# A change to a kernel

A Trainium2 kernel in Tile. Each change is traced through the code before it is run; then its result is given, and at the end why.

## The inputs

From the reference program:

~~~python
D_MODEL = 1024
BATCH = 1
SEQ = 512
DEPTH = 2
DEC_BATCH = 8
DEC_SEQ = 1
PAST_LEN = 1024
PAGE_SIZE = 128
N_A_LAYERS = DEPTH // 2
N_B_LAYERS = DEPTH - N_A_LAYERS
HG_HEADS = 8
HG_DK = D_MODEL // HG_HEADS
HG_DV = D_MODEL // HG_HEADS
HG_CHUNK = 64
N_Q_HEADS = 16
N_KV_HEADS = 4
GROUP = N_Q_HEADS // N_KV_HEADS
HEAD_DIM = D_MODEL // N_Q_HEADS
WINDOW = 128
D_FF = 4 * D_MODEL
ROPE_THETA = 10000.0
EPS = 1e-6
ATTN_SCALE = 1.0 / math.sqrt(HEAD_DIM)
kernel_name = "yoco_hgrn2_swa_sink_decoder_step"
F32 = jnp.float32
_drawn_inputs = setup_inputs
def setup_inputs(seed: int = 0) -> dict:
    key = jax.random.key(seed)
    ks = jax.random.split(key, 32)
    n = lambda k, shape, s: jax.random.normal(k, shape, dtype=F32) * s
    D = D_MODEL
    return {
        "x_prompt": n(ks[0], (BATCH, SEQ, D), 1.0),
        "x_sample": n(ks[1], (DEC_BATCH, DEC_SEQ, D), 1.0),
        "c_prompt": n(ks[2], (BATCH, D), 1.0),
        "c_sample": n(ks[3], (DEC_BATCH, D), 1.0),
        "state_hgrn": n(ks[4], (N_A_LAYERS, DEC_BATCH, HG_HEADS, HG_DK, HG_DV), 0.3),
        "cache_k": n(ks[5], (DEC_BATCH, WINDOW, N_KV_HEADS, HEAD_DIM), 1.0),
        "cache_v": n(ks[6], (DEC_BATCH, WINDOW, N_KV_HEADS, HEAD_DIM), 1.0),
        "w_ada": n(ks[7], (DEPTH, D, 6 * D), 0.5 * D ** -0.5),
        "b_ada": n(ks[8], (DEPTH, 6 * D), 0.02),
        "norm1_g": 1.0 + n(ks[9], (DEPTH, D), 0.02),
        "norm2_g": 1.0 + n(ks[10], (DEPTH, D), 0.02),
        "hg_w_in": n(ks[11], (N_A_LAYERS, D, 4 * D), D ** -0.5),
        "hg_w_out": n(ks[12], (N_A_LAYERS, D, D), D ** -0.5),
        "hg_lower_bounds": n(ks[13], (N_A_LAYERS, D), 0.1),
        "hg_gn_g": 1.0 + n(ks[14], (N_A_LAYERS, HG_DV), 0.02),
        "kv_w_ada": n(ks[15], (D, 2 * D), 0.5 * D ** -0.5),
        "kv_b_ada": n(ks[16], (2 * D,), 0.02),
        "kv_norm_g": 1.0 + n(ks[17], (D,), 0.02),
        "w_kv": n(ks[18], (D, 2 * N_KV_HEADS * HEAD_DIM), D ** -0.5),
        "k_norm_g": 1.0 + n(ks[19], (HEAD_DIM,), 0.02),
        "w_q": n(ks[20], (N_B_LAYERS, D, N_Q_HEADS * HEAD_DIM), D ** -0.5),
        "q_norm_g": 1.0 + n(ks[21], (N_B_LAYERS, HEAD_DIM), 0.02),
        "sinks": n(ks[22], (N_B_LAYERS, N_Q_HEADS), 0.5),
        "w_o": n(ks[23], (N_B_LAYERS, N_Q_HEADS * HEAD_DIM, D), (N_Q_HEADS * HEAD_DIM) ** -0.5),
        "w_up": n(ks[24], (DEPTH, D, D_FF), D ** -0.5),
        "w_down": n(ks[25], (DEPTH, D_FF, D), D_FF ** -0.5),
    }
def setup_inputs(seed=0):
    import zlib
    import numpy as np
    out = dict(_drawn_inputs(seed))
    spreads = {}
    factors = {'norm1_g': 2.794,
     'norm2_g': 4.55,
     'hg_gn_g': 8.0,
     'kv_norm_g': 8.929,
     'k_norm_g': 7.855,
     'q_norm_g': 64.0,
     'sinks': 64.0,
     'kv_b_ada': 2.837}
    for name, (base, spread) in spreads.items():
        noise = np.random.default_rng([zlib.crc32(name.encode()), seed]).standard_normal(out[name].shape)
        drawn = base * np.exp(spread * noise) if base else spread * noise
        out[name] = __import__('jax').numpy.asarray(drawn.astype(out[name].dtype))
    for name, factor in factors.items():
        out[name] = (out[name] * factor).astype(out[name].dtype)
    return out
~~~

## The kernel

This version passes the check below. Parts that the changes do not touch are left out, as marked.

~~~python
from contextlib import ExitStack
import concourse.bass as bass
import concourse.tile as tile
from concourse import mybir
from concourse.masks import make_identity
from concourse._compat import with_exitstack
F32 = mybir.dt.float32
F32R = mybir.dt.float32r
U32 = mybir.dt.uint32
AF = mybir.ActivationFunctionType
ALU = mybir.AluOpType
AX = mybir.AxisListType
P = 128
D = 1024
KT = D // P
L = 512
NS = 8
T = L + NS
HEADS = 8
NB = L // P
FF = 4096
NQ, NKV, HD = 16, 4, 64
GROUP = NQ // NKV
EPS = 1e-6
LEVELS = (1, 2, 4, 8, 16)
WB = 3
TCARGS = dict(schedule_with_timeline_sim=True)
HALVES = ((0, 256), (256, 520))
SH1, SC1, G1, SH2, SC2, G2 = range(6)
KVSH, KVSC = 12, 13
def _ap(base, offset, dims):
    return bass.AP(base.tensor, base.offset + offset, [list(base.ap[0])] + [list(d) for d in dims])
@with_exitstack
def yoco_kernel(ctx: ExitStack, tc: tile.TileContext, I, O, dbg=None):
    nc = tc.nc
    pe, dve, act, pool, sp = nc.tensor, nc.vector, nc.scalar, nc.gpsimd, nc.sync
    def open_pool(stack, name, bufs=1, psum=False, side=None):
        if psum:
            return stack.enter_context(tc.tile_pool(name=name, bufs=bufs, space=bass.MemoryType.PSUM))
        return stack.enter_context(tc.tile_pool(name=name, bufs=bufs, side=side))
# ... lines 41 to 45 left out
    def bank(tag):
        return banks[tag].tile([P, 512], F32, name=f"ps_{tag}")
    def ps():
        return bank("c")
    def ps1():
        return bank("e")
    def dump(name, ap):
        if dbg is not None and name in dbg:
            sp.dma_start(out=dbg[name], in_=ap)
    ident = cst.tile([P, P], F32, name="ident")
    make_identity(nc, ident)
    ones = cst.tile([P, P], F32, name="ones")
    pool.memset(ones, 1.0)
    X = cst.tile([P, KT, T], F32, name="X")
    A = cst.tile([P, 2, KT, T], F32R, name="A")
    MOD = cst.tile([P, 14, KT, 9], F32, name="MOD")
    cT = cst.tile([P, 3, KT, 32], F32, name="cT")
    BT = cst.tile([P, 112], F32, name="BT")
    GT = cst.tile([P, 49], F32, name="GT")
    lbt = cst.tile([P, 2, KT], F32, name="lbt")
    acc = cst.tile([P, 5 * P], F32, name="acc")
    pool.memset(acc[:, T:], 0.0)
    pool.memset(cT, 0.0)
    snks = cst.tile([P, 2], F32, name="snks")
    pool.memset(snks, 0.0)
    expo = cst.tile([P, 8], F32, name="expo")
# ... lines 72 to 74 left out
    KVN = GT[:, 32:40]
    GN = GT[:, 48:49]
    def bc(ap, axis, n):
        a = ap.unsqueeze(axis)
        s = list(a.shape)
        s[axis] = n
        return a.broadcast_to(s)
    def ada_load(vec, half):
        if vec < 12:
            src = I["w_ada"][vec // 6, :, (vec % 6) * D + half * 512:(vec % 6) * D + half * 512 + 512]
        else:
            src = I["kv_w_ada"][:, (vec - 12) * D + half * 512:(vec - 12) * D + half * 512 + 512]
        src = src.rearrange("(r k p) f -> r p k f", p=P, k=4)
        for r in range(2):
            wt = adas["p"].tile([P, 4, 512], F32, name=adas.get("n", "adaw"))
            sp.dma_start(out=wt, in_=src[r])
            yield wt
    def ada(slices, wts=None, wait=False):
        acc_ps = bank("d" if wts else "e")
        n = len(slices)
        for i, (vec, half) in enumerate(slices):
            for r, wt in enumerate(wts or ada_load(vec, half)):
                for kk in range(4):
                    pe.matmul(acc_ps[32 * kk:32 * kk + 32, :], cT[:, i, 4 * r + kk, :], wt[:, kk, :],
                              start=(i == 0 and r == 0), stop=(i == n - 1 and r == 1))
            if i < n - 1 or wait:
                yield
        sb = acc[:, 0:512] if wts else tmp.tile([P, 512], F32, name="adasb", bufs=1, tag="dg")
        act.copy(sb, acc_ps)
        tp = ps1()
        for t in range(4):
            pe.transpose(out=tp[:, t * P:(t + 1) * P], in_=sb[:, t * P:(t + 1) * P], identity=ident)
        red = tmp.tile([P, 4, 27], F32, name="adared", bufs=1)[:, :, 0:9 * n]
        dve.tensor_reduce(red, tp.rearrange("p (t g j) -> p t j g", t=4, g=4)[:, :, 0:9 * n, :], axis=AX.X, op=ALU.add)
        for i, (vec, half) in enumerate(slices):
            ks = slice(half * 4, half * 4 + 4)
            b = BT[:, vec * 8 + half * 4:vec * 8 + half * 4 + 4]
            dst = MOD[:, vec, ks, :]
            dve.tensor_tensor(dst, red[:, :, 9 * i:9 * i + 9], bc(b, 2, 9), ALU.add)
            g = {SC1: N1[0], SC2: N2[0], 6 + SC1: N1[1], 6 + SC2: N2[1], KVSC: KVN}.get(vec)
            if g is not None:
                dve.scalar_tensor_tensor(dst, dst, 1.0, bc(g[:, ks], 2, 9), ALU.add, ALU.mult)
        yield
    def ada_steps(*vecs, wait=False):
        slices = [(v, h) for v in vecs for h in range(2)]
        return [it for i in range(0, len(slices), 3) for it in [ada(slices[i:i + 3], None, wait)] * (len(slices[i:i + 3]) + wait)]
    def square_acc(j, h):
        a, b = HALVES[h]
        if j == 0:
            act.activation(acc[:, a:b], X[:, 0, a:b], AF.Square)
        else:
            sq = tmp.tile([P, 264], F32, name="sq", tag="t")
            act.activation(sq[:, 0:b - a], X[:, j, a:b], AF.Square)
            dve.tensor_tensor(acc[:, a:b], acc[:, a:b], sq[:, 0:b - a], ALU.add)
    def rstd_bcast(h):
        a, b = HALVES[h]
        t0, nt = ((0, 2), (2, 3))[h]
        pm = ps()
        for t in range(nt):
            pe.matmul(pm[:, t:t + 1], acc[:, (t0 + t) * P:(t0 + t + 1) * P], ones[:, 0:1], start=True, stop=True)
        return rstd_from(pm[:, 0:nt], h)
    def rstd_from(sums, h):
        nt = sums.shape[1]
        a, b = HALVES[h]
        rs = tmp.tile([P, 2, 3], F32, name="rs", bufs=2)
        dve.tensor_scalar(rs[:, 0, 0:nt], sums, 1.0 / D, EPS, ALU.mult, ALU.add)
        pool.tensor_tensor(rs[:, 1, 0:nt], rs[:, 0, 0:nt], expo[:, 0:nt], ALU.pow)
        dg = tmp.tile([P, 4, P], F32, name="dg", bufs=1, tag="dg")
        dve.tensor_tensor(dg[:, 0:nt], bc(ident, 1, nt), bc(rs[:, 1, 0:nt], 2, P), ALU.mult)
        rb = ps()
        pe.matmul(rb[:, 0:b - a], ones, dg.rearrange("p a b -> p (a b)")[:, 0:b - a], start=True, stop=True)
        return rb[:, 0:b - a]
    def split_into(dst_hi, dst_lo, src, lo_eng=None):
        act.copy(dst_hi, src)
        (lo_eng or dve).tensor_tensor(dst_lo, src, dst_hi.bitcast(F32), ALU.subtract)
    def modulate(A, rb, h, va, vb, js=range(KT), pooled=True):
        a = HALVES[h][0]
        for j in js:
            t = tmp.tile([P, 264], F32, name="h0", tag="t")[:, 0:256]
            dve.scalar_tensor_tensor(t, X[:, j, a:a + 256], MOD[:, va, j, 8:9], rb[:, 0:256], ALU.mult, ALU.mult)
            hi, lo = A[:, 0, j, a:a + 256], A[:, 1, j, a:a + 256]
            if pooled and (h == 0 or j % 2):
                act.activation(t, t, AF.Identity, bias=MOD[:, vb, j, 8:9])
                split_into(hi, lo, t, pool)
            else:
                act.activation(hi, t, AF.Identity, bias=MOD[:, vb, j, 8:9])
                dve.scalar_tensor_tensor(lo, t, MOD[:, vb, j, 8:9], hi.bitcast(F32), ALU.add, ALU.subtract)
            if h and j == js[0]:
                ks = slice(js[0], js[-1] + 1)
                hs = tmp.tile([P, KT, NS], F32, name="hs", bufs=1)[:, ks]
                dve.tensor_tensor(hs, X[:, ks, L:T], MOD[:, va, ks, 0:NS], ALU.mult)
                dve.tensor_tensor(hs, hs, bc(rb[:, 256:264], 1, len(js)), ALU.mult)
                dve.tensor_tensor(hs, hs, MOD[:, vb, ks, 0:NS], ALU.add)
                split_into(A[:, 0, ks, L:T], A[:, 1, ks, L:T], hs)
    def norm_modulate(h, va, vb):
        modulate(A, rstd_bcast(h), h, va, vb)
    def load_w(src, raw=None):
        nk, cols = src.shape[0] // P, src.shape[1]
        raw = (wp.tile([P, 2048], F32, name="wraw") if raw is None else raw)[:, 0:nk * cols].rearrange("p (k f) -> p k f", k=nk)
        sp.dma_start(out=raw, in_=src.rearrange("(k p) f -> p k f", p=P))
        return raw
    def split_w(raw, lo_eng=None, w=None):
        nk, cols = raw.shape[1], raw.shape[2]
        if w is None:
            w = wp.tile([P, 2, 1024], F32R, name="wsp", bufs=WB)[:, :, 0:nk * cols]
        w = w.rearrange("p s (k f) -> p s k f", k=nk)
        split_into(w[:, 0], w[:, 1], raw, lo_eng)
        return w
    def mm_half(w, A, h, k0=0):
        a, b = HALVES[h]
        nk = w.shape[2]
        m = bank("ab"[h])
        for k in range(nk):
            for wi, ai in ((0, 0), (0, 1), (1, 0)):
                pe.matmul(m[:, 0:b - a], w[:, wi, k, :], A[:, ai, k0 + k, a:b],
                          start=(k == 0 and wi == 0 and ai == 0), stop=(k == nk - 1 and wi == 1))
        return m[:, 0:b - a]
    def residual(m, j, h, vg):
        a = HALVES[h][0]
        xv = X[:, j, a:a + 256]
        dve.scalar_tensor_tensor(xv, m[:, 0:256], MOD[:, vg, j, 8:9], xv, ALU.mult, ALU.add)
        if h:
            t = tmp.tile([P, NS], F32, name="xst")
            dve.tensor_tensor(t, m[:, 256:264], MOD[:, vg, j, 0:NS], ALU.mult)
            dve.tensor_tensor(X[:, j, L:T], X[:, j, L:T], t, ALU.add)
    def project(wsrc, A, vg, k0=0, nk=KT, fs=range(KT), by_half=False, lo_eng=None, after=None, done=None, ws=None, swap=False):
        for hs in (((0,), (1,)) if by_half else ((1, 0) if swap else (0, 1),)):
            raw = {}
            for j in fs:
                if ws:
                    w = ws[j]
                else:
                    if j // 2 not in raw:
                        cols = [f for f in fs if f // 2 == j // 2]
                        raw[j // 2] = load_w(wsrc[k0 * P:(k0 + nk) * P, cols[0] * P:(cols[-1] + 1) * P]), cols[0]
                    r, f0 = raw[j // 2]
# ... lines 211 to 217 left out
    def mlp(l, ups, fill, after, done=None, wide=None):
        U = {}
        def up_tile(u, j, h, w):
            a, b = HALVES[h]
            m = mm_half(w, A, h)
            r = tmp.tile([P, 264], F32, name="rl", bufs=2)[:, 0:b - a]
            act.activation(r, m, AF.Relu)
            dve.tensor_tensor(r, r, r, ALU.mult)
            split_into(u[:, 0, j, a:b], u[:, 1, j, a:b], r)
        def up_chunk(c):
            u = ups[c % 2].tile([P, 2, KT, T], F32R, name="u")
# ... lines 229 to 234 left out
            for g in groups:
                for h in range(2):
                    for j in g:
                        if j // 2 not in raw:
                            raw[j // 2] = load_w(wsrc[:, (j // 2) * 256:(j // 2 + 1) * 256])
                        if h == 0:
                            w[j] = split_w(raw[j // 2][:, :, (j % 2) * P:(j % 2 + 1) * P],
                                           pool if c == 0 and j < 5 else None, w0[:, j] if c == 0 and j < w0.shape[1] else None)
                        up_tile(u, j, h, w[j])
                for _ in range(-(-len(fill) // (9 - 3 * (c - 1) - g[0] // 3 if c else 10 + (g[0]==0)))):
                    next(fill.pop(0))
            U[c] = u
        def down_chunk(c):
            project(I["w_down"][l, c * D:(c + 1) * D, :], U.pop(c), 6 * l + G2, by_half=(c == 3 and l == 0), swap=(c == 3 and l == 1),
                    after=after if c == 3 else None, done=done if c == 3 else None)
        up_chunk(0)
        for c in range(1, 4):
# ... lines 252 to 254 left out
    with ExitStack() as st:
        sup = open_pool(st, "sup")
        adas["p"] = open_pool(st, "adaS", 8)
        C = sup.tile([72, P], F32, name="C")
        sp.dma_start(out=C[0:64, :], in_=I["c_sample"].rearrange("j (k p) -> (j k) p", p=P))
        sp.dma_start(out=C[64:72, :], in_=I["c_prompt"].rearrange("j (k p) -> (j k) p", p=P))
        xs = sup.tile([NS, D], F32, name="xs")
        xt = sup.tile([P, NB, D], F32, name="xt")
# ... lines 263 to 265 left out
        BR = sup.tile([112, P], F32, name="BR")
        GR = sup.tile([49, P], F32, name="GR")
# ... lines 268 to 277 left out
        sig = sup.tile([72, P], F32, name="sig")
        act.activation(sig, C, AF.Sigmoid)
        dve.tensor_tensor(sig, sig, C, ALU.mult)
        p0 = ps()
        pe.transpose(out=p0[:, 0:72], in_=sig, identity=ident[0:72, 0:72])
        for i in range(3):
            dve.tensor_copy(cT[:, i, :, 9 * i:9 * i + 9], p0[:, 0:72].rearrange("p (j k) -> p k j", k=KT))
        p1 = ps()
        pe.transpose(out=p1[:, 0:112], in_=BR, identity=ident[0:112, 0:112])
        pe.transpose(out=p1[:, 112:161], in_=GR, identity=ident[0:49, 0:49])
        dve.tensor_copy(BT, p1[:, 0:112])
        dve.tensor_copy(GT, p1[:, 112:161])
        sums = sup.tile([P, 5], F32, name="sums")
        dve.memset(sums, 0.0)
        for n in range(5):
            src = xt[:, n, :] if n < NB else xs
            sq = A[0:src.shape[0], 0].rearrange("p k t -> p (k t)")[:, 0:D]
            act.activation(sq, src, AF.Square, accum_out=sums[0:src.shape[0], n:n + 1])
        for j in range(KT):
            pj = bank("ab"[j % 2])
            for n in range(NB):
                pe.transpose(out=pj[:, n * P:(n + 1) * P], in_=xt[:, n, j * P:(j + 1) * P], identity=ident)
            dve.tensor_copy(X[:, j, 0:L], pj)
        p2 = ps()
        for j in range(KT):
            pe.transpose(out=p2[:, j * NS:(j + 1) * NS], in_=xs[:, j * P:(j + 1) * P], identity=ident[0:NS, 0:NS])
# ... lines 304 to 311 left out
        lm = sup.tile([P, 4, KT], F32, name="lm")
# ... lines 313 to 317 left out
        dve.tensor_tensor(lbt[:, 0], lm[:, 3], lm[:, 3], ALU.subtract)
        dve.tensor_scalar(lbt[:, 1], lbt[:, 0], -1.0, 1.0, ALU.mult, ALU.add)
    dump("X0", X)
    with ExitStack() as st:
        hg = open_pool(st, "hg")
        hg2 = open_pool(st, "hg2", 2)
        adas["p"] = open_pool(st, "adaA", 2)
        o32 = hg.tile([P, HEADS, T], F32, name="o32")
        masks = hg.tile([P, 1 + len(LEVELS), 32], F32, name="masks")
        sp.dma_start(out=masks, in_=I["hg_masks"].rearrange("l s t -> s l t"))
        masks_u = masks.bitcast(U32)
        for b4 in range(4):
            sp.dma_start(out=snks[32 * b4:32 * b4 + 8, :], in_=I["sinks"][0].rearrange("(v r) -> r v", r=8))
        dlt = hg.tile([P, 12], F32, name="dlt")
        sp.dma_start(out=dlt, in_=I["hg_delta"])
        smps = [(hg.tile([P, 2, 2, 4, 16], F32, name=f"skv{i}"), hg.tile([P, 2, 32], F32, name=f"sq{i}")) for i in range(2)]
# ... lines 334 to 336 left out
        kTs = [hg.tile([P, P], F32R, name=f"skT{i}") for i in range(2)]
        for t in kTs:
            pool.memset(t.bitcast(F32), 0.0)
        fss = [hg.tile([P, 2, NS], F32, name=f"fs{i}") for i in range(2)]
        atts = [hg.tile([P, NB, P], F32, name=f"att{i}") for i in range(2)]
# ... lines 342 to 344 left out
        def proj(grp, head, act_A):
            if first and grp < 2:
                w = split_w(first.pop(0))
            else:
                w = split_w(load_w(win[:, grp * D + head * P:grp * D + (head + 1) * P]))
            for h in range(2):
                yield HALVES[h], mm_half(w, act_A, h)
        def proj_head(hd, out):
            KQ = hg2.tile([P, 2, T], F32, name="KQ")
            E = hg2.tile([P, 2, T], F32, name="E")
            V = hg2.tile([P, T], F32, name="V")
            pool.memset(E[:, 0, 0:L], 1.0)
            for (a, b), m in proj(1, hd, A):
                s = hg2.tile([P, 264], F32, name="sg")[:, 0:b - a]
                act.activation(s, m, AF.Sigmoid)
                act.activation(E[:, 1, a:b], s, AF.Identity, scale=lbt[:, 1, hd:hd + 1], bias=lbt[:, 0, hd:hd + 1])
                act.activation(KQ[:, 0, a:b], E[:, 1, a:b], AF.Identity, scale=-1.0, bias=ones[:, 0:1])
                yield
            for (a, b), m in proj(0, hd, A):
                s = hg2.tile([P, 264], F32, name="sg")[:, 0:b - a]
                act.activation(s, m, AF.Sigmoid)
                dve.tensor_tensor(KQ[:, 1, a:b], m, s, ALU.mult)
                yield
            for (a, b), m in proj(2, hd, A):
                act.copy(V[:, a:b], m)
                if a == 0:
                    yield
            i, (skv, sq), fs = hd % 2, smps[hd // 2 % 2], fss[hd // 2 % 2]
            sh = hg2.tile([P, 2, NS], F32R, name="sh")
            for z, src in enumerate((KQ[:, 0, L:T], V[:, L:T])):
                hi = sh[:, z].bitcast(F32)
                g = skv[:, z, i, :, 0:NS]
                pool.tensor_copy(sh[:, z], src)
                pool.tensor_copy((g[:, 0:2], g[:, 0::2])[z], bc(hi, 1, 2))
                pool.tensor_tensor((g[:, 2:4], g[:, 1::2])[z], bc(src, 1, 2), bc(hi, 1, 2), ALU.subtract)
            pool.tensor_copy(sq[:, i, 0:NS], KQ[:, 1, L:T])
            pool.tensor_copy(fs[:, i, :], E[:, 1, L:T])
            out[hd] = KQ, E, V
            yield
        def gram(lhs, rhs, g):
            for c in range(NB):
                for r in range(0, P, 32):
                    sl = slice(c * P + r, c * P + r + 32)
                    pe.matmul(g[r:r + 32, c * 32:(c + 1) * 32], lhs[:, sl], rhs[:, sl], start=True, stop=True)
            return g[:, 0:NB * 32].rearrange("p (c t) -> p c t", c=NB)
        def scan_head(h, KQ, E, V):
            att = atts[h % 2]
            diag = hg2.tile([P, NB, 32], F32, name="diag")
            vT = bank("d")
            for c in range(NB):
                pe.transpose(out=vT[:, c * P:(c + 1) * P], in_=V[:, c * P:(c + 1) * P], identity=ident)
            vts = hg2.tile([P, L], F32, name="vts", bufs=1)
            act.copy(vts, vT)
            g = gram(KQ[:, 0, :], KQ[:, 1, :], ps())
            dve.tensor_tensor(diag, g, bc(masks[:, 0], 1, NB), ALU.mult)
            big = {}
            for li, m in enumerate((1, 2, 4, 8, 16, 32, 64)):
                nb = L // (2 * m)
                dims = [[2 * m, nb], [T + m, 2], [1, m]]
                QK = hg2.tile([P, L], F32, name="QK", bufs=3)
                dve.tensor_tensor(_ap(QK, 0, [[2 * m, nb], [m, 2], [1, m]]), _ap(KQ, 0, dims), _ap(E, 0, dims), ALU.mult)
                tot = _ap(E, T + 2 * m - 1, [[2 * m, nb], [-m, 2], [0, m]])
                dve.tensor_tensor(_ap(E, 0, dims), _ap(E, 0, dims), tot, ALU.mult)
                if m <= 16:
                    if m in (1, 4, 16):
                        yield
                        pair = ps()
                    g = gram(QK, QK, pair[:, li % 2 * P:])
                    dve.copy_predicated(diag, bc(masks_u[:, 1 + li, :], 1, NB), g)
                else:
                    big[m] = QK
            g = ps()
            for c in range(NB):
                q = big[64][:, c * P:(c + 1) * P]
                pe.matmul(g[0:64, c * 64:(c + 1) * 64], q[:, 0:64], q[:, 64:128], start=True, stop=True)
            for c in range(NB):
                for b in range(2):
                    q = big[32][:, c * P + 64 * b:c * P + 64 * b + 64]
                    pe.matmul(g[64 * b:64 * b + 32, 256 + c * 32:256 + (c + 1) * 32], q[:, 0:32], q[:, 32:64],
                              start=True, stop=True)
            act.copy(att[0:64, :, 64:128], g[0:64, 0:256].rearrange("p (c t) -> p c t", c=NB))
            for b in range(2):
                act.copy(att[64 * b:64 * b + 32, :, 64 * b + 32:64 * b + 64],
                         g[64 * b:64 * b + 32, 256:384].rearrange("p (c t) -> p c t", c=NB))
            for r in range(0, P, 32):
                act.copy(att[r:r + 32, :, r:r + 32], diag[r:r + 32])
            dve.tensor_tensor(KQ[:, :, 0:L], KQ[:, :, 0:L], E[:, :, 0:L], ALU.mult)
            yield
            kT = bank("d")
            for c in range(NB):
                pe.transpose(out=kT[:, c * P:(c + 1) * P], in_=KQ[:, 0, c * P:(c + 1) * P], identity=ident)
            kts = hg2.tile([P, L], F32, name="kts", bufs=1)
            act.copy(kts, kT)
            yield
            kv = bank("d")
            for c in range(NB):
                pe.matmul(kv[:, c * P:(c + 1) * P], kts[:, c * P:(c + 1) * P], vts[:, c * P:(c + 1) * P],
                          start=True, stop=True)
            S = hg2.tile([P, NB, P], F32, name="S", bufs=1)
            act.copy(S[:, 0], kv[:, 0:P])
            for c in range(1, NB):
                dve.scalar_tensor_tensor(S[:, c], S[:, c - 1], E[:, 1, c * P + P - 1:c * P + P], kv[:, c * P:(c + 1) * P],
                                         ALU.mult, ALU.add)
            d = sp.dma_start(out=O["hg_p"][0, 0, h], in_=S[:, NB - 1])
            with tc.issue_after(d.ins):
                for cache, out in (("cache_k", "k_s"), ("cache_v", "v_s")):
                    sp.dma_start(out=O[out][h, 0:P - 1].rearrange("j h d -> (j h d)").rearrange("(r c) -> r c", r=16),
                                 in_=I[cache][h, 1:P].rearrange("j h d -> (j h d)").rearrange("(r c) -> r c", r=16))
            yield
            po = ps()
            for c in range(NB):
                cs = slice(c * P, (c + 1) * P)
                pe.matmul(po[:, cs], att[:, c, :], vts[:, cs], start=True, stop=(c == 0))
                if c:
                    pe.matmul(po[:, cs], KQ[:, 1, cs], S[:, c - 1], start=False, stop=True)
            sq = hg2.tile([P, NB, P], F32, name="osq", bufs=1)
            ms = hg2.tile([P, NB], F32, name="oms")
            for c in range(NB):
                act.activation(sq[:, c], po[:, c * P:(c + 1) * P], AF.Square, accum_out=ms[:, c:c + 1])
            dve.tensor_scalar(ms, ms, 1.0 / P, EPS, ALU.mult, ALU.add)
            pool.tensor_tensor(ms, ms, expo[:, 0:NB], ALU.pow)
            dve.tensor_tensor(sq, po.rearrange("p (c v) -> p c v", c=NB), bc(ms, 2, P), ALU.mult)
            yield
            pt = bank("d")
            for c in range(NB):
                pe.transpose(out=pt[:, c * P:(c + 1) * P], in_=sq[:, c, :], identity=ident)
            act.activation(o32[:, h, 0:L], pt, AF.Copy, scale=GN)
            yield
        def sample_pair(p):
            (skv, sq), fs = smps[p % 2], fss[p % 2]
            S = hg.tile([P, 2, NS, P], F32, name="Ss")
            for i in range(2):
                sp.dma_start(out=S[:, i], in_=I["state_hgrn"][0, :, 2 * p + i].rearrange("b d v -> d b v"))
                for b in range(NS):
                    act.activation(S[:, i, b], S[:, i, b], AF.Copy, scale=fs[:, i, b:b + 1])
            tp = ps1()
            for z in range(2):
                pe.transpose(out=tp[:, z * P:(z + 1) * P], in_=skv[:, z].rearrange("p i g b -> p (i g b)"), identity=ident)
            for i in range(2):
                act.copy(kTs[i][64 * i:64 * i + 64], tp[64 * i:64 * i + 64, 0:P])
            vx = hg2.tile([P, NS, P], F32R, name="vx", bufs=1)
            for b in range(NS):
                act.activation(vx[:, b], tp[:, P:2 * P], AF.Copy, scale=dlt[:, b:b + 1])
            for i in range(2):
                for b in range(2):
                    yield
                    kv = ps1()
                    pe.matmul(kv, kTs[i], vx[:, 4 * b:4 * b + 4, :], start=True, stop=True)
                    sv = S[:, i, 4 * b:4 * b + 4, :]
                    dve.tensor_tensor(sv, sv, kv.rearrange("p (b v) -> p b v", b=4), ALU.add)
                sp.dma_start(out=O["hg_s"][0, :, 2 * p + i].rearrange("b d v -> d b v"), in_=S[:, i])
            yield
            po = ps1()
            for i in range(2):
                for b in range(2):
                    r = 64 * i + 32 * b
                    pe.matmul(po[r:r + 32, :], sq[:, i, :], S[:, i, 4 * b:4 * b + 4, :], start=True, stop=True)
            oo = hg2.tile([P, 4, P], F32, name="oo", bufs=1)
            dve.tensor_tensor(oo, po.rearrange("p (b v) -> p b v", b=4), bc(dlt[:, 8:12], 2, P), ALU.mult)
            od = hg2.tile([P, P], F32, name="od", bufs=1)
            dve.tensor_reduce(od, oo.rearrange("p b v -> p v b"), axis=AX.X, op=ALU.add)
            osq = hg2.tile([P, P], F32, name="odq", bufs=1)
            ms = hg2.tile([P, 1], F32, name="odm")
            act.activation(osq, od, AF.Square, accum_out=ms)
            dve.tensor_scalar(ms, ms, 1.0 / P, EPS, ALU.mult, ALU.add)
            pool.tensor_tensor(ms, ms, expo[:, 0:1], ALU.pow)
            act.activation(od, od, AF.Copy, scale=ms)
            yield
            pt = ps1()
            pe.transpose(out=pt[:, 0:P], in_=od, identity=ident)
            act.activation(o32[:, 2 * p:2 * p + 2, L:T].rearrange("p i (c r) -> p i c r", c=2),
                           _ap(pt, 0, [[64, 2], [36, 2], [1, 4]]), AF.Copy, scale=GN)
            yield
        def gates(heads):
            for hd in heads:
                for (a, b), m in proj(3, hd, A):
                    s = hg2.tile([P, 264], F32, name="sg")[:, 0:b - a]
                    act.activation(s, m, AF.Sigmoid)
                    dve.tensor_tensor(s, m, s, ALU.mult)
                    pool.tensor_tensor(o32[:, hd, a:b], o32[:, hd, a:b], s, ALU.mult)
                    yield
        ready = {}
        for _ in proj_head(0, ready):
            pass
        fillA = ada_steps(G1, SH2, SC2, wait=True)
        pairs = [sample_pair(p) for p in range(4)]
        at_chain = {}
        for k, c in enumerate((0, 2, 4, 5, 14, 16, 18, 19)):
            at_chain[c] = fillA[k]
        for p, c in enumerate((7, 20, 30, 42)):
            for k in range(7):
                at_chain[c + k] = pairs[p]
        with tc.manual_schedule(engines={mybir.EngineType.PE}):
            scans, chain = [], 0
            for hd in range(HEADS):
                dense = proj_head(hd + 1, ready) if hd < HEADS - 1 else gates(range(6))
                scans.append(scan_head(hd, *ready.pop(hd)))
                for _ in dense:
                    for sc in list(scans):
                        if next(sc, 0) == 0:
                            scans.remove(sc)
                    if chain in at_chain:
                        next(at_chain.pop(chain), None)
                    chain += 1
            for sc in scans:
                for _ in sc:
                    pass
            for c in sorted(at_chain):
                next(at_chain[c], None)
        for _ in gates((6, 7)):
            pass
        dump("o32", o32)
        for j in range(HEADS):
            split_into(A[:, 0, j, :], A[:, 1, j, :], o32[:, j, :])
        project(I["hg_w_out"][0], A, G1, by_half=True, after=square_acc, done=lambda h: norm_modulate(h, SC2, SH2))
    dump("X1", X)
    rbs = acc[:, 0:T]
    stR = ctx.enter_context(ExitStack())
# ... lines 563 to 568 left out
    rope = kvp.tile([P, 2, 5, HD], F32, name="rope")
    gkq = kvp.tile([P, 2, HD], F32, name="gkq")
    Kt = kvp.tile([P, 5, NKV, HD], F32, name="Kt")
    Vt = kvp.tile([P, 5, NKV, HD], F32, name="Vt")
    wkv = []
    def load_kv():
# ... lines 575 to 578 left out
        w_all = upA.tile([P, 2, KT, T], F32R, name="u").rearrange("p a b c -> p (a b c)")
        for half in range(2):
            raw = load_w(I["w_kv"][:, half * 256:(half + 1) * 256], adas["p"].tile([P, 2048], F32, name="adaw"))
# ... lines 582 to 584 left out
            wkv.append([w[:, :, k, :] for k in range(KT)])
            yield
    loader = load_kv()
    def square_and_load(j, h):
        square_acc(j, h)
        if (j, h) in ((2, 0), (5, 0)):
            next(loader)
    def kv_norm(h):
        a, b = HALVES[h]
        rb = rstd_bcast(h)
        act.copy(rbs[:, a:b], rb)
        modulate(A, rb, h, KVSC, KVSH)
    with ExitStack() as st:
# ... lines 598 to 600 left out
        mlp(0, (upA, upB), fill, square_and_load, kv_norm, lambda: upB.tile([P, 2, KT, T], F32R, name='u').rearrange('p a b c -> p (a b c)')[:, 0:8192].rearrange('p (j s f) -> p j s f', j=4, s=2))
        adas.update(p=wp, n="wraw")
    dump("X2", X)
    A2 = upB.tile([P, 2, KT, T], F32R, name="u")
    with ExitStack() as st:
        H2 = HD // 2
        def head_rms(src, nr, tag):
            s3 = src.rearrange("p (h d) -> p h d", d=HD)
            sq = kvp2.tile([P, 256], F32, name="hsq", bufs=1)
            sqv = sq[0:nr].rearrange("p (h d) -> p h d", d=HD)
            act.activation(sqv, s3, AF.Square)
            ms = kvp2.tile([P, 4], F32, name=tag, bufs=4)
            m = ms[0:nr]
            dve.tensor_reduce(m, sqv, axis=AX.X, op=ALU.add)
            dve.tensor_scalar(m, m, HD * EPS, None, ALU.add)
            pool.tensor_tensor(m, m, expo[0:nr, 0:4], ALU.pow)
            return m
        def rotate(src, nr, n, dst):
            s3 = src.rearrange("p (h d) -> p h d", d=HD)
            sw = kvp2.tile([P, 256], F32, name="hsw", bufs=1)[0:nr]
            dve.tensor_tensor(sw.rearrange("p (h c d) -> p h c d", c=2, d=H2),
                              _ap(src, H2, [[HD, 4], [-H2, 2], [1, H2]]),
                              bc(rope[0:nr, 1, n].rearrange("p (c d) -> p c d", c=2), 1, 4), ALU.mult)
            dve.tensor_tensor(dst, s3, bc(rope[0:nr, 0, n], 1, 4), ALU.mult)
            pool.tensor_tensor(dst, dst, sw.rearrange("p (h d) -> p h d", d=HD), ALU.add)
        def load_tok_w(src):
            raw = load_w(src)
            ws = [split_w(raw[:, 4 * q:4 * q + 4]) for q in range(2)]
            return [ws[k // 4][:, :, k % 4, :] for k in range(KT)]
        def tok_proj(A, w, n):
            nr = P if n < NB else NS
            cs = slice(n * P, n * P + nr)
            m = bank("a")
            for k in range(KT):
                for ai, wi in ((0, 0), (0, 1), (1, 0)):
                    pe.matmul(m[0:nr, 0:256], A[:, ai, k, cs], w[k][:, wi, :],
                              start=(k == 0 and ai == 0 and wi == 0), stop=(k == KT - 1 and ai == 1))
            return m[0:nr, 0:256]
        def keys_values(n, half):
            nr = P if n < NB else NS
            m = tok_proj(A, wkv[half], n)
            if half:
                act.copy(Vt[0:nr, n], m.rearrange("p (h d) -> p h d", d=HD))
                return
            rs = head_rms(m, nr, "krs")
            kn = kvp2.tile([P, NKV, HD], F32, name="qt")[0:nr]
            dve.tensor_tensor(kn, m.rearrange("p (h d) -> p h d", d=HD), bc(rs, 2, HD), ALU.mult)
            pool.tensor_tensor(kn, kn, bc(gkq[0:nr, 0], 1, NKV), ALU.mult)
            rotate(kn.rearrange("p h d -> p (h d)"), nr, n, Kt[0:nr, n])
        for n, half in ((0, 0), (1, 0), (0, 1), (1, 1)):
# ... lines 651 to 663 left out
        g = gkq[:, 1]
        pool.tensor_tensor(rope[:, 0], rope[:, 0], bc(g, 1, 5), ALU.mult)
        for z in range(2):
            sv = rope[:, 1, :, z * H2:(z + 1) * H2]
            pool.tensor_tensor(sv, sv, bc(g[:, (1 - z) * H2:(2 - z) * H2], 1, 5), ALU.mult)
        at = open_pool(st, "at")
        at2 = open_pool(st, "at2", 2)
        amask = at.tile([P, 3, P], F32, name="amask")
        sp.dma_start(out=amask, in_=I["att_masks"].rearrange("c s t -> s c t"))
        snk = at.tile([P, 2, NQ], F32, name="snk")
        sp.dma_start(out=snk[:, 0], in_=I["sinks"][0].partition_broadcast(P))
        dve.tensor_scalar(snk[:, 1], snk[:, 0], -1.0, None, ALU.mult)
        kTs = [at.tile([P, 2, L], F32R, name=f"kT{i}") for i in range(2)]
        dV = at.tile([P, NB, NKV, HD], F32, name="dV")
        pool.tensor_tensor(dV[:, 1:NB], Vt[:, 1:NB], Vt[:, 0:NB - 1], ALU.subtract)
        def keys(kvh):
            kT = kTs[kvh % 2]
            tp = ps()
            kd = at2.tile([P, NB, 2, HD], F32, name="kd", bufs=1)
            pool.tensor_copy(kd, bc(Kt[:, 0:NB, kvh], 2, 2))
            for n in range(NB):
                pe.transpose(out=tp[:, n * P:(n + 1) * P], in_=kd[:, n].rearrange("p a d -> p (a d)"), identity=ident)
            split_into(kT[:, 0], kT[:, 1], tp)
        def queries(kvh, n, w):
            m = tok_proj(A2, w, n)
            rs = head_rms(m, P, "qrs")
            qt = kvp2.tile([P, GROUP, HD], F32, name="qt")
            rotate(m, P, n, qt)
            return rs, qt
        def scores(kvh, n, rs, qt):
            kT = kTs[kvh % 2]
            tp = ps()
            for hp in range(2):
                pe.transpose(out=tp[:, hp * P:(hp + 1) * P], in_=qt[:, 2 * hp:2 * hp + 2].rearrange("p a d -> p (a d)"),
                             identity=ident)
            qT = at2.tile([P, 2, 256], F32R, name="qT")
            split_into(qT[:, 0], qT[:, 1], tp[:, 0:256])
            sc = at2.tile([P, GROUP, P], F32, name="sc", bufs=4)
            k0 = max(0, n - 1) * P
            wd = (n + 1) * P - k0
            gvs = [bank("b")[:, 0:2 * wd].rearrange("p (e t) -> p e t", e=2) for _ in range(2)]
            for hp in range(2):
                for i, (qi, ki) in enumerate(((0, 0), (0, 1), (1, 0))):
                    for e in range(2):
                        r = slice(64 * e, 64 * e + 64)
                        pe.matmul(gvs[e][:, hp], qT[r, qi, hp * P:(hp + 1) * P], kT[r, ki, k0:k0 + wd],
                                  start=(i == 0), stop=(i == 2))
            for e, gv in enumerate(gvs):
                sv = sc[:, e::2, :]
                if n:
                    act.copy(sv, gv[:, :, P:2 * P])
                    dve.copy_predicated(sv, bc(amask[:, 0].bitcast(U32), 1, 2), gv[:, :, 0:P])
                else:
                    dve.tensor_tensor(sv, gv, bc(amask[:, 2], 1, 2), ALU.add)
            hs = slice(GROUP * kvh, GROUP * (kvh + 1))
            mx = at2.tile([P, 3, GROUP], F32, name="mx", bufs=3)
# ... lines 720 to 722 left out
            for h in range(GROUP):
                act.activation(sc[:, h], sc[:, h], AF.Exp, scale=rs[:, h:h + 1], bias=mx[:, 0, h:h + 1],
                               accum_out=mx[:, 2, h:h + 1])
            dve.tensor_tensor(mx[:, 1], snk[:, 0, hs], mx[:, 0], ALU.add)
            act.activation(mx[:, 1], mx[:, 1], AF.Exp)
            dve.tensor_tensor(mx[:, 2], mx[:, 2], mx[:, 1], ALU.add)
            dve.reciprocal(mx[:, 2], mx[:, 2])
            pool.tensor_tensor(sc, sc, bc(mx[:, 2], 2, P), ALU.mult)
            return sc
        def values(kvh, n, sc):
            pt = ps()
            for h in range(GROUP):
                pe.transpose(out=pt[:, h * P:(h + 1) * P], in_=sc[:, h], identity=ident)
            ptv = pt.rearrange("p (h t) -> p h t", h=GROUP)
            pc = at2.tile([P, 2, GROUP, P], F32, name="pc")
            dve.tensor_tensor(pc[:, 1], ptv, bc(amask[:, 1], 1, GROUP), ALU.mult)
            if n:
                act.copy(pc[:, 0], ptv)
            po = bank("d")
            for b in ((0, 1) if n else (1,)):
                for e in range(2):
                    v = (Vt if b == 0 or n == 0 else dV)[:, n - 1 + b, kvh, :]
                    pe.matmul(po[64 * e:64 * e + 64, 0:256], v, pc[:, b, e::2, :],
                              start=(b == 0 or n == 0), stop=(b == 1))
# ... lines 747 to 749 left out
        qz = at.tile([P, NS, 32], F32, name="qz")
        pool.memset(qz, 0.0)
        def sample_attention(kvp, qs):
            hs = slice(2 * kvp, 2 * kvp + 2)
            def window(cache):
                dst = at.tile([P, NS, P], F32, name="win")
                sp.dma_start(out=dst.rearrange("p b (h d) -> p b h d", h=2),
                             in_=I[cache].rearrange("b j h d -> j b h d")[:, :, hs])
                return dst
            Ks = window("cache_k")
            tp = ps1()
            for g in range(GROUP):
                pe.transpose(out=tp[:, g * NS:(g + 1) * NS], in_=qs[:, g].rearrange("p c d -> p (c d)"),
# ... lines 763 to 767 left out
            kn = at2.tile([P, NS], F32, name="kn")
            act.copy(kn, tp[:, 32:40])
            kcT = []
            for bq in range(2):
                kT = ps1()
                for b4 in range(4):
                    pe.transpose(out=kT[:, b4 * P:(b4 + 1) * P], in_=Ks[:, 4 * bq + b4, :], identity=ident)
                kcT.append(at2.tile([P, 4, P], F32, name="ssc", bufs=3))
# ... lines 776 to 778 left out
            sp.dma_start(out=Vs[0:1], in_=Vt[0:NS, 4, hs].rearrange("p h d -> p (h d)"))
            g = ps1()
            for b in range(NS):
                b4, bq = b % 4, b // 4
                pe.matmul(g[32 * b4:32 * b4 + 32, bq * P:(bq + 1) * P], qz[:, b, :], kcT[bq][:, b4, :],
                          start=True, stop=True)
            sc = at2.tile([P, 4, P], F32, name="ssc", bufs=3)[:, 0:2]
            act.copy(sc, g[:, 0:2 * P].rearrange("p (s t) -> p s t", s=2))
            mx = at2.tile([P, 4, 2], F32, name="smx")
# ... lines 788 to 793 left out
            for h in range(2):
                act.activation(sc[:, h], sc[:, h], AF.Exp, bias=mx[:, 1, h:h + 1],
                               accum_out=mx[:, 3, h:h + 1])
            dve.tensor_tensor(mx[:, 3], mx[:, 3], mx[:, 2], ALU.add)
            dve.reciprocal(mx[:, 3], mx[:, 3])
            dve.tensor_tensor(sc, sc, bc(mx[:, 3], 2, P), ALU.mult)
            pt = ps1()
            for h in range(2):
                pe.transpose(out=pt[:, h * P:(h + 1) * P], in_=sc[:, h], identity=ident)
            pts = at2.tile([P, 4, P], F32, name="ssc", bufs=3)[:, 0:2]
            act.copy(pts, pt[:, 0:2 * P].rearrange("p (s t) -> p s t", s=2))
            po = ps1()
            pov = po[:, 0:32].rearrange("p (f b) -> p f b", b=NS)
            for b in range(NS):
                for c in range(2):
                    col = 32 * (b % 4) + 4 * c
                    for e in range(2):
                        pe.matmul(pov[64 * e:64 * e + 64, 2 * c:2 * c + 2, b], Vs[:, b, c * HD:(c + 1) * HD],
                                  pts[:, b // 4, col + e:col + 4:2], start=True, stop=True)
            fs = slice(4 * kvp, 4 * kvp + 4)
            split_into(A[:, 0, fs, L:T], A[:, 1, fs, L:T], pov)
        def sample_queries(kvh, w, qs):
            m = tok_proj(A2, w, 4)
            rs = head_rms(m, NS, "qrs")
            t = kvp2.tile([P, GROUP, HD], F32, name="qt")[0:NS]
            rotate(m, NS, 4, t)
            pool.tensor_tensor(qs[:, :, kvh % 2, :], t, bc(rs, 2, HD), ALU.mult)
        wo = I["w_o"][0]
        wo2 = []
# ... lines 823 to 825 left out
        for i in range(len(steps) + 4):
# ... lines 827 to 830 left out
            if i < len(steps):
                kvh, n = steps[i]
                if n == 0:
                    w = load_tok_w(I["w_q"][0, :, kvh * 256:(kvh + 1) * 256])
                    keys(kvh)
                    if kvh % 2 == 0:
                        qs = at.tile([NS, GROUP, 2, HD], F32, name="qs")
# ... lines 838 to 842 left out
            if len(steps) <= i < len(steps) + 4:
                c = i - len(steps)
                if not wo2:
                    w_all = upB.tile([P, 2, KT, T], F32R, name="u").rearrange("p a b c -> p (a b c)")
# ... lines 847 to 860 left out
    with ExitStack() as st:
# ... lines 862 to 865 left out
        def store(j, h):
            t = ps()
            y = yp.tile([P, 2, P], F32, name="y")
            for n in range(2):
                pe.transpose(out=t[:, n * P:(n + 1) * P], in_=X[:, j, (2 * h + n) * P:(2 * h + n + 1) * P], identity=ident)
            act.copy(y, t[:, 0:256].rearrange("p (n f) -> p n f", n=2))
            sp.dma_start(out=ypr[:, 2 * h:2 * h + 2, j * P:(j + 1) * P], in_=y)
            if h:
                pe.transpose(out=t[0:NS, 256:384], in_=X[:, j, L:T], identity=ident)
                ys = yp.tile([NS, P], F32, name="ys")
                act.copy(ys, t[0:NS, 256:384])
                sp.dma_start(out=ysr[:, j * P:(j + 1) * P], in_=ys)
        mlp(1, (upA, upB), [], store, wide=lambda: open_pool(st, 'wide').tile([P, 3, 2, 1024], F32R, name='wide'))
_INS = ['x_prompt', 'x_sample', 'c_prompt', 'c_sample', 'state_hgrn', 'cache_k', 'cache_v',
# ... lines 880 to 882 left out
_OUTS = [('y_p', (1, 512, 1024)), ('y_s', (8, 1, 1024)), ('hg_p', (1, 1, 8, 128, 128)),
# ... lines 884 to 904 left out
def kernel(**inputs):
# ... lines 906 to 912 left out
    data = {n: _np.ascontiguousarray(inputs[n]) for n in _INS}
    data.update(_constants())
    for name, a in data.items():
        arrays[f"in_{name}_dram"] = a
        I[name] = nc.dram_tensor(f"in_{name}_dram", a.shape, _mybir.dt.from_np(a.dtype), kind="ExternalInput").ap()
    for name, shape in _OUTS:
        O[name] = nc.dram_tensor(f"out_{name}_dram", shape, F32, kind="ExternalOutput").ap()
# ... lines 920 to 924 left out
~~~

## The check

Each version is built for the chip and then run in the instruction-level simulator with its race detector on. The run must end, and the outputs must be finite and agree with the reference within bounds. A version can fail by a data race, a semaphore race, a deadlock, NaN or inf, wrong values, a read of memory that it has not written, or a refusal by the build. The simulator fills memory that was never written with NaN and refuses most reads of bytes that still belong to an earlier tile. Tile gives a tile its slot at its first write; tiles of one tag take their slots in the order in which the code first writes them, while other ready work may be reordered; a deadlock over slots is found when the kernel is built.

## Change 1, to the kernel above

~~~diff
--- before.py
+++ after.py
@@ -401,18 +401,18 @@
             for li, m in enumerate((1, 2, 4, 8, 16, 32, 64)):
                 nb = L // (2 * m)
                 dims = [[2 * m, nb], [T + m, 2], [1, m]]
-                QK = hg2.tile([P, L], F32, name="QK", bufs=3)
+                QK = hg2.tile([P, L], F32, name="QK", bufs=4)
                 dve.tensor_tensor(_ap(QK, 0, [[2 * m, nb], [m, 2], [1, m]]), _ap(KQ, 0, dims), _ap(E, 0, dims), ALU.mult)
                 tot = _ap(E, T + 2 * m - 1, [[2 * m, nb], [-m, 2], [0, m]])
                 dve.tensor_tensor(_ap(E, 0, dims), _ap(E, 0, dims), tot, ALU.mult)
-                if m <= 16:
-                    if m in (1, 4, 16):
-                        yield
-                        pair = ps()
-                    g = gram(QK, QK, pair[:, li % 2 * P:])
-                    dve.copy_predicated(diag, bc(masks_u[:, 1 + li, :], 1, NB), g)
-                else:
-                    big[m] = QK
+                big[m] = QK
+                if m in (2, 8, 64):
+                    yield
+                    pair = ps()
+                    lis = {2: (0, 1), 8: (2, 3), 64: (4,)}[m]
+                    grams = [gram(big[1 << i], big[1 << i], pair[:, i % 2 * P:]) for i in lis]
+                    for i, g in zip(lis, grams):
+                        dve.copy_predicated(diag, bc(masks_u[:, 1 + i, :], 1, NB), g)
             g = ps()
             for c in range(NB):
                 q = big[64][:, c * P:(c + 1) * P]
@@ -475,8 +475,6 @@
             S = hg.tile([P, 2, NS, P], F32, name="Ss")
             for i in range(2):
                 sp.dma_start(out=S[:, i], in_=I["state_hgrn"][0, :, 2 * p + i].rearrange("b d v -> d b v"))
-                for b in range(NS):
-                    act.activation(S[:, i, b], S[:, i, b], AF.Copy, scale=fs[:, i, b:b + 1])
             tp = ps1()
             for z in range(2):
                 pe.transpose(out=tp[:, z * P:(z + 1) * P], in_=skv[:, z].rearrange("p i g b -> p (i g b)"), identity=ident)
@@ -490,8 +488,9 @@
                     yield
                     kv = ps1()
                     pe.matmul(kv, kTs[i], vx[:, 4 * b:4 * b + 4, :], start=True, stop=True)
-                    sv = S[:, i, 4 * b:4 * b + 4, :]
-                    dve.tensor_tensor(sv, sv, kv.rearrange("p (b v) -> p b v", b=4), ALU.add)
+                    for j in range(4 * b, 4 * b + 4):
+                        dve.scalar_tensor_tensor(S[:, i, j], S[:, i, j], fs[:, i, j:j + 1],
+                                                 kv[:, (j - 4 * b) * P:(j - 4 * b + 1) * P], ALU.mult, ALU.add)
                 sp.dma_start(out=O["hg_s"][0, :, 2 * p + i].rearrange("b d v -> d b v"), in_=S[:, i])
             yield
             po = ps1()
@@ -510,7 +509,7 @@
             pool.tensor_tensor(ms, ms, expo[:, 0:1], ALU.pow)
             act.activation(od, od, AF.Copy, scale=ms)
             yield
-            pt = ps1()
+            pt = bank("d")
             pe.transpose(out=pt[:, 0:P], in_=od, identity=ident)
             act.activation(o32[:, 2 * p:2 * p + 2, L:T].rearrange("p i (c r) -> p i c r", c=2),
                            _ap(pt, 0, [[64, 2], [36, 2], [1, 4]]), AF.Copy, scale=GN)
@@ -529,10 +528,10 @@
         fillA = ada_steps(G1, SH2, SC2, wait=True)
         pairs = [sample_pair(p) for p in range(4)]
         at_chain = {}
-        for k, c in enumerate((0, 2, 4, 5, 14, 16, 18, 19)):
+        for k, c in enumerate((0, 2, 4, 5, 13, 15, 17, 18)):
             at_chain[c] = fillA[k]
-        for p, c in enumerate((7, 20, 30, 42)):
-            for k in range(7):
+        for p, c in enumerate((7, 21, 31, 42)):
+            for k in (0, 1, 2, 3, 4, 5, 9):
                 at_chain[c + k] = pairs[p]
         with tc.manual_schedule(engines={mybir.EngineType.PE}):
             scans, chain = [], 0
~~~

### Trace

1. The diff in order.
   - Scan loop: tag `QK` goes from 3 to 4 slots of 2048 bytes. All seven QK tiles enter `big`. Grams for levels 1 to 16 move into blocks at m = 2, 8, 64, using `pair` (bank tag c) and then `diag`.
   - `sample_pair`: the ScalarE scaling of `S` by `fs` is removed.
   - Same function: one `tensor_tensor` add per kv bank becomes four `scalar_tensor_tensor` over `S`, `fs` and `kv` (tag e).
   - Last transpose of a pair: tag e becomes tag d.
   - `at_chain`: second ada group goes to 13, 15, 17, 18. Pairs start at 7, 21, 31, 42 with offsets 0 to 5 and 9.

2. Gram values. At m=2 `big` holds 1 and 2, and `lis` (0,1) reads `big[1]`, `big[2]` into columns 0:128 and 128:256. At m=8, (2,3) reads 4 and 8. At m=64, (4,) reads 16 into columns 0:128. Masks `1 + i` are 1 to 5, as `1 + li` gave. Each QK is computed from KQ and E before E is multiplied by `tot`, and that order is untouched. After the loop `big[64]` and `big[32]` are still present. Every column of `g` that `copy_predicated` reads is written by 4 chunks times 4 row groups of `gram`. The values are the same.

3. Accumulate bits in `pair`: could the second gram's `start=True` spoil the first? The Trainium skill (PSUM) says that the flag clears bits over bank and quadrant, not data. Every gram matmul is a single start/stop, so nothing later adds to the first gram. Both grams now precede both VectorE reads, and the tracked dependence on the tile keeps TensorE and VectorE off the bank together. Closed.

4. Does the yield count move? Old yields were at m = 1, 4, 16; the new ones are at 2, 8, 64, three each. Segments: seg0 writes QK1 and QK2; seg1 grams 1, 2 and writes QK4, QK8; seg2 grams 4, 8 and writes QK16, QK32, QK64; seg3 grams 16, 64, 32; seg4 kT; seg5 kv; seg6 po; seg7 pt. The scan's phase against the dense work is unchanged.

5. QK slots under fixed TensorE order. Slots in sequence: 1,2,4,8 take 0 to 3; 16 takes slot 0 (gram 1 issued in seg1); 32 takes slot 1 (gram 2); 64 takes slot 2 (gram 4, issued in seg2 before the write). The next head's QK1 takes slot 3 (gram 8, long issued). Each dense head from 0 to 6 gives six steps, so such a head h runs seg0 to seg5 there, and seg6 and seg7 run in the next one. QK use ends at seg3, so in traced order two heads never hold QK together. No TensorE instruction waits on a slot freed by a later one.

6. Bank tag c: seg1 and seg2 take one pair each, seg3 takes a pair and then `g`, each read out inside its segment. That is the old sequence.

7. Space: growth is 2048 bytes per partition. Printed tiles give about 61.4 KB for `cst`, 33.5 KB for `hg`, 47.7 KB for `hg2` with four QK, 16.4 KB for `adaA`, 24.6 KB for `wsp`. The sum is about 183.5 KB against about 212,800 bytes, before `wraw` (8192 each) and `tmp` (roughly 7 KB). With two `wraw` slots about 206.9 KB results, some 6 KB under. The slot counts of `wp` and `tmp`, and lines 41 to 45, 334 to 336 and 342 to 344, are left out, so the total cannot be formed exactly. A small risk remains here.

8. The new update. For i and b in 0..1, j runs 4b to 4b+3 and the kv slice is `(j-4b)*P`: b=0 gives j=0 at 0:128 and j=3 at 384:512; b=1 gives j=4 at 0:128 and j=7 at 384:512. All eight states are updated once per i. The formula S*fs + kv equals scaling followed by the add. `fs[:, i, j:j+1]` is a [P,1] scalar. The only PSUM input is `kv`, within the one-tensor limit that the Trainium skill (PSUM) gives for VectorE, and all inputs start at partition 0. The output is fp32 in SBUF. Legal. Each `S[:, i]` is loaded by its DMA before this, and the store to `hg_s` follows both b trips.

9. `fs` is now read in calls 2 to 5, not only in call 1. Is it overwritten first? Head n writes `fs` in the code just before chain 6n-1. Pair p needs head 2p+1, ready at chain 12p+5: 5, 17, 29, 41, against starts 7, 21, 31, 42. The overwriting head 2p+4 comes at 12p+23: 23 for pair 0, whose calls are 7 to 12 and 16; 35 for pair 1, whose calls are 21 to 26 and 30. Pairs 2 and 3 have no overwriter. `skv` and `sq` share the same bounds. Closed.

10. Call count: four kv yields, one before po, one before the transpose, one last, so seven calls, matching seven offsets. Chains are 7–12,16; 21–26,30; 31–36,40; 42–47,51. None coincides with 0,2,4,5,13,15,17,18 or with another pair, so no dictionary entry is overwritten.

11. Does bank e deadlock? Each ada group has four calls. Group 2 takes `acc_ps` in tag e at 13 and empties it at 18. With one e bank, an e allocation at chain 16 would make TensorE wait on a copy that needs its own later matmuls. Pair 0's call 7 falls exactly at 16, and it now uses tag d. Pair 1 first takes e at 21. Pair 0's last e use is at 12, before 13. Group 1 ends at 5, before 7. Closed by `pt = bank("d")`.

12. Tag d at these points: chain 16 is head 2 step 4, where `kT` is copied to `kts` in the same segment. Chain 30 is head 5 step 0, after `vT` and its copy; `vts` has one slot, freed by head 4's seg6, which runs first as the older scan. Chain 40 is again a seg4. At 51 scan 7 has finished its segments at 42 to 49. Every d tile, the new one included, is read within its own call, so one d bank suffices. The `_ap` reads up to column 64+36+3 = 103 of the 128 written.

13. `o32` sample columns must precede their gates. Dense head 7 is `gates(range(6))`, chains 42 to 53. Gate 4's second half is traced at 51 and pair 2 wrote at 40. Pair 3 writes heads 6 and 7 at 51, before `gates((6, 7))`. Pairs 0 and 1 finish at 16 and 30. Correct.

14. One-slot tiles across pairs: `Ss` is last read by po in call 6 (12, 26, 36) and by the store DMAs; the next first writes are at 21, 31, 42. `od` lives from call 6 to call 7, and no other pair starts between. `vx` ends at call 5. No cycle.

15. Weighing: no race, slot cycle, stale read or changed value appears. The riskiest new access is the delayed transpose of pair 0 at chain 16 inside the ada group's hold of e, closed by the move to tag d. What remains is the unseen part of the SBUF sum. The forecast is a pass.

Verdict before the run: it passes the check (chance of passing: 90 in 100).

### Result

The version passed the check. It also gave the right result on a Trainium2 chip.

## Why change 1 passed

A near version read memory that it had not written, or went out of bounds:

~~~text
RuntimeError: Attempt to read data for sbuf tensor o32_406 (id: 62) accessed memory that's potentially conflicting with
  - xt_110 (line 262, id: 20)
~~~

From that version to this one:

~~~diff
--- before.py
+++ after.py
@@ -531,5 +531,5 @@
         for k, c in enumerate((0, 2, 4, 5, 13, 15, 17, 18)):
             at_chain[c] = fillA[k]
-        for p, c in enumerate((7, 21, 30, 42)):
+        for p, c in enumerate((7, 21, 31, 42)):
             for k in (0, 1, 2, 3, 4, 5, 9):
                 at_chain[c + k] = pairs[p]
~~~

The easiest break was one key of `at_chain`. It is a Python dict, so a second write of a key drops the first pair's call without an error. `sample_pair` yields seven times, and its seventh call makes the first write of a pair's sample columns, `act.activation(o32[:, 2 * p:2 * p + 2, L:T]...`.

With `enumerate((7, 21, 31, 42))` and offsets `(0, 1, 2, 3, 4, 5, 9)`, pair 1 holds keys 21 to 26 and 30, and pair 2 holds 31 to 36 and 40. All seven calls survive for each pair.

The near version starts pair 2 at 30. That key, 21 + 9, is overwritten, so pair 1 is resumed six times and never writes `o32[:, 2:4, L:T]`. `gates` then reads `o32[:, hd, a:b]` for heads 2 and 3 over those columns. The message fits: a read of `o32_406` meets bytes still belonging to `xt_110`, a tile of the earlier `sup` pool. It does not name the reading instruction; the second half of gate 2 is the likely first one. The deciding rule, one call per key and seven calls per pair, comes from the code. The refusal of bytes of an earlier tile is the checker's rule, shown by the message.

The trace in hindsight. The forecast was right. Step 10 decided it: seven calls, seven offsets, no shared key; a recount gives 28 distinct pair keys, none among the eight ada keys. Step 13 names the consumer, the gates. Step 15 ranks chain 16 as riskiest, while the near run broke at key 30, which step 10 had closed.

Step 9 is false where it says `fs` is read "in calls 2 to 5, not only in call 1": after the change call 1 reads no `fs`; only calls 2 to 5 do. Its bounds hold.

Step 7 rested on left-out pool lines and guessed slot counts; the build settles that doubt, since the kernel fits. Step 11's single bank for tag e is also unprinted. A run with that transpose left in tag e is not run.

To carry over. When generator calls are scheduled through a dict keyed by step, list every key of every generator after a shift of starts or offsets, and check that no key repeats and that each generator gets as many calls as it needs to reach its last write.
